# A change to a kernel

A Trainium2 kernel in raw Bass. Each change is traced through the code before it is run; then its result is given, and at the end why.

## The inputs

From the reference program:

~~~python
D_MODEL = 1024
BATCH = 1
SEQ = 256
DEPTH = 1
GRID_W = 64
CTX_LEN = 256
MIX_W = D_MODEL
POOL_W = MIX_W // 2
SSM_W = MIX_W - POOL_W
POOL_WINDOWS = (2, 4, 8, 16)
POOL_GROUPS = len(POOL_WINDOWS)
POOL_GW = POOL_W // POOL_GROUPS
SSM_GROUP = 16
SSM_GROUPS = SSM_W // SSM_GROUP
SSM_STATE = 64
N_EXPERTS = 32
N_EXPERT_GROUPS = 4
EXPERTS_PER_GROUP = N_EXPERTS // N_EXPERT_GROUPS
TOP_K = 2
D_EXPERT = D_MODEL // 2
ROUTE_BLOCK = 128
EPS = 1e-6
DT_MIN = 0.001
DT_MAX = 0.1
N_MOD = 6
kernel_name = "hybrid_pool_s5_moe_prefix_dit"
_drawn_inputs = setup_inputs
def setup_inputs(seed: int = 0) -> dict:
    key = jax.random.key(seed)
    ks = jax.random.split(key, 32)
    nrm = lambda k, shape, s: jax.random.normal(k, shape, jnp.float32) * s
    D = D_MODEL
    G, P, I = SSM_GROUPS, SSM_STATE, SSM_GROUP
    a_im_init = jnp.broadcast_to(math.pi * jnp.arange(P, dtype=jnp.float32), (DEPTH, 2, G, P))
    return {
        "x": nrm(ks[0], (BATCH, SEQ, D), 1.0),
        "c": nrm(ks[1], (BATCH, D), 1.0),
        "ctx": nrm(ks[2], (BATCH, CTX_LEN, D), 1.0),
        "c_ctx": nrm(ks[3], (D,), 1.0),
        "w_mod": nrm(ks[4], (DEPTH, D, N_MOD * D), 0.5 * D ** -0.5),
        "b_mod": nrm(ks[5], (DEPTH, N_MOD * D), 0.02),
        "g_mix": 1.0 + nrm(ks[6], (DEPTH, D), 0.02),
        "g_ffn": 1.0 + nrm(ks[7], (DEPTH, D), 0.02),
        "w_in": nrm(ks[8], (DEPTH, D, MIX_W), D ** -0.5),
        "w_out": nrm(ks[9], (DEPTH, MIX_W, D), MIX_W ** -0.5),
        "w_pool": nrm(ks[10], (DEPTH, POOL_GROUPS, POOL_GW, POOL_GW), POOL_GW ** -0.5),
        "s_pool": 1.0 + nrm(ks[11], (DEPTH, POOL_W), 0.02),
        "ssm_a_re": -0.5 + nrm(ks[12], (DEPTH, 2, G, P), 0.01),
        "ssm_a_im": a_im_init + nrm(ks[13], (DEPTH, 2, G, P), 0.01),
        "ssm_log_dt": jax.random.uniform(ks[14], (DEPTH, 2, G), jnp.float32, math.log(DT_MIN), math.log(DT_MAX)),
        "ssm_b_re": nrm(ks[15], (DEPTH, 2, G, P, I), (2 * I) ** -0.5),
        "ssm_b_im": nrm(ks[16], (DEPTH, 2, G, P, I), (2 * I) ** -0.5),
        "ssm_c_re": nrm(ks[17], (DEPTH, 2, G, I, P), (2 * P) ** -0.5),
        "ssm_c_im": nrm(ks[18], (DEPTH, 2, G, I, P), (2 * P) ** -0.5),
        "ssm_d": nrm(ks[19], (DEPTH, SSM_W), 1.0),
        "w_glu": nrm(ks[20], (DEPTH, SSM_W, SSM_W), SSM_W ** -0.5),
        "b_glu": nrm(ks[21], (DEPTH, SSM_W), 0.02),
        "w_router": nrm(ks[22], (D, N_EXPERTS), D ** -0.5),
        "b_router": nrm(ks[23], (N_EXPERTS,), 0.01),
        "w_gate": nrm(ks[24], (DEPTH, N_EXPERTS, D, D_EXPERT), D ** -0.5),
        "w_up": nrm(ks[25], (DEPTH, N_EXPERTS, D, D_EXPERT), D ** -0.5),
        "w_down": nrm(ks[26], (DEPTH, N_EXPERTS, D_EXPERT, D), D_EXPERT ** -0.5),
        "g_final": 1.0 + nrm(ks[27], (D,), 0.02),
    }
def setup_inputs(seed=0):
    import zlib
    import numpy as np
    out = dict(_drawn_inputs(seed))
    spreads = {}
    factors = {'ctx': 47.864,
     'c_ctx': 29.344,
     'g_mix': 3.061,
     's_pool': 3.651,
     'ssm_a_re': 62.56,
     'ssm_a_im': 19.977,
     'ssm_log_dt': 27.597,
     'ssm_b_re': 24.272,
     'ssm_b_im': 29.68,
     'ssm_c_re': 58.885,
     'ssm_c_im': 23.416,
     'b_glu': 46.817,
     'g_final': 9.646,
     'g_ffn': 4.044}
    for name, (base, spread) in spreads.items():
        noise = np.random.default_rng([zlib.crc32(name.encode()), seed]).standard_normal(out[name].shape)
        drawn = base * np.exp(spread * noise) if base else spread * noise
        out[name] = __import__('jax').numpy.asarray(drawn.astype(out[name].dtype))
    for name, factor in factors.items():
        out[name] = (out[name] * factor).astype(out[name].dtype)
    return out
~~~

## The kernel

This version passes the check below. Parts that the changes do not touch are left out, as marked.

~~~python
import itertools
from contextlib import ExitStack
import numpy as np
import concourse.bass as bass
from concourse import mybir
ALU = mybir.AluOpType
ACT = mybir.ActivationFunctionType
AX = mybir.AxisListType
F32 = mybir.dt.float32
I32 = mybir.dt.int32
P = 128
GRID = 64
WINDOWS = (2, 4, 8, 16)
L = 8
SG = 16
SLOTS = 32
BIG = 65536.0
HUGE = 1e30
EPS = 1e-6
MAGIC = 12582912.0
TWO_PI = 6.283185307179586
PI_A = 6.28125
PI_B = float(np.float32(int((TWO_PI - PI_A) * 2 ** 21) / 2 ** 21))
PI_C = float(np.float32(TWO_PI - PI_A - PI_B))
C_ID, C_UP, C_ONE, C_IOTA, C_STACK, C_COLS = 0, 128, 256, 384, 512, 544
V_C, V_CC, V_GM, V_GF, V_SP, V_D, V_BG, V_B2, V_A = 0, 8, 16, 24, 32, 36, 40, 44, 52
V_COLS = V_A + 3 * 32
def shape_constants():
    k = np.zeros((P, C_COLS), np.float32)
    k[:, C_ID:C_ID + P] = np.eye(P)
    k[:, C_UP:C_UP + P] = np.triu(np.ones((P, P)), 1)
    k[:, C_ONE:C_ONE + P] = 1.0
    k[:, C_IOTA:C_IOTA + 4 * SLOTS] = np.arange(4 * SLOTS) % SLOTS
    k[:, C_STACK:C_STACK + 32] = np.tile(np.eye(32), (4, 1))
    return k
def pooling_matrices():
    t = np.arange(P)
    m = np.zeros((P, len(WINDOWS), P), np.float32)
    for g, w in enumerate(WINDOWS):
        row, at = t // GRID, t % GRID
        lo, hi = np.maximum(at - w // 2, 0), np.minimum(at + w // 2, GRID)
        inside = (row[:, None] == row[None, :]) & (at[:, None] >= lo[None, :]) & (at[:, None] < hi[None, :])
        m[:, g] = inside / (hi - lo)[None, :].astype(np.float32) - np.eye(P)
    return m.reshape(P, -1)
def hybrid_block(nc, x, ctx, w_mod, columns, ssm_bc, b_mod_rows, w_in, w_out, w_pool, w_glu, w_router, b_router,
                 w_gate, w_up, w_down, g_final, consts, pool_consts, out):
    D = x.shape[2]
    KD = D // P
    T = x.shape[1]
    NT = T // P
    NE = w_router.shape[1]
    NGRP = 4
    EPG = NE // NGRP
    F = w_gate.shape[3]
    FC = F // P
    NC = T // L
    DG = 32
    GP = 16
    with ExitStack() as stack:
        def sb(name, floats, dt=F32):
            return stack.enter_context(nc.sbuf_tensor(name, [P, floats], dt))
        sems = {}
        def S(name):
            if name not in sems:
                sems[name] = stack.enter_context(nc.semaphore(name))
            return sems[name]
        wts = sb("wts", 2 * 12288)
        ra = sb("ra", 8192)
# ... lines 69 to 77 left out
        sil = sb("sil", KD * 32)
# ... lines 79 to 82 left out
        ms, rstd, mhalf = small[:, 0:4], small[:, 4:8], small[:, 8:9]
        ms2, rstd2 = small[:, 12:16], small[:, 16:20]
        ps = stack.enter_context(nc.psum_tensor("ps", [P, 8, 512], F32))
# ... lines 86 to 93 left out
        ST = wts[:, 4096:12288].rearrange("p (h d r g m) -> p h d r g m", h=2, d=2, r=2, g=8)
        WBs = wts[:, 12288:16384].rearrange("p (k n) -> p k n", k=KD)
        WBp = wts[:, 16384:20480].rearrange("p (k n) -> p k n", k=KD)
        TT = wts[:, 4096:8192].rearrange("p (t n) -> p t n", t=L)
        E = wts[:, 20480:20992]
# ... lines 99 to 108 left out
        SS = wts[:, 20480:24576]
        HP = ra[:, 2048:4096].rearrange("p (r g c) -> p r g c", r=2, g=DG)
        SA = rc[:, :].rearrange("p (d r g s j) -> p d r g s j", d=2, r=2, g=GP, s=L)
        MO = rc[:, :].rearrange("p (d r g n) -> p d r g n", d=2, r=2, g=GP)
        Br = cb[:, 0:1024].rearrange("p (d r g j) -> p d r g j", d=2, r=2, g=GP)
        CT = cb[:, 1024:2048].rearrange("p (d r g j) -> p d r g j", d=2, r=2, g=GP)
        BC = cb[:, 0:2048]
# ... lines 116 to 120 left out
        KS = cb[:, 2048:3072].rearrange("p (d q s j) -> p d q s j", d=2, q=4, s=L)
        KT = ra[:, 2048:3072].rearrange("p (d n) -> p d n", d=2)
        modrow = mr[:, :].rearrange("p (r n) -> p r n", r=3)
        LP = lam[:, :].rearrange("p (k r g) -> p k r g", k=9, r=2)
        PW = ps[:, 7, :].rearrange("p (d r g s) -> p d r g s", d=2, r=2, g=GP)
        LPv = LP.rearrange("p k r (d g) -> p d r g k", d=2)
        silc = sil[:, :].rearrange("p (k m) -> p k m", k=KD)
        MC = mcol[:, :].rearrange("p (v k q) -> p v k q", v=6, k=KD)
# ... lines 129 to 132 left out
        G = rc[:, 2048:3072].rearrange("p (q t c) -> p q t c", q=4, t=L)
# ... lines 134 to 138 left out
        gfb = r2[:, 0:1024]
        A2b = rc[:, 0:1024]
        x2 = rc[:, 6144:8192].rearrange("p (t d) -> p t d", t=NT)
        xn2 = ra[:, 0:2048].rearrange("p (t d) -> p t d", t=NT)
# ... lines 143 to 150 left out
        oS = cb[:, 0:2048].rearrange("p (n d) -> p n d", n=4)
        PT = cb[:, 2592:2848].rearrange("p (t n) -> p t n", t=NT)
        Pm = cb[:, 2848:3104].rearrange("p (t e s) -> p t e s", t=NT, e=4)
        PG = cb[:, 3104:3360].rearrange("p (t e s) -> p t e s", t=NT, e=4)
        rt = cb[:, 2048:4096]
        NCOL = 4 * NE + 4
# ... lines 157 to 165 left out
        def tv(n):
            return vt[:, V_A + 32 * n:V_A + 32 * n + 32] if n <= T_LDT else tmpv[:, n, :]
# ... lines 168 to 189 left out
        TURNS = (0, 1, 4, 5, 2, 3, 10, 11, 6, 7, 12, 13, 8, 9, 14, 15)
        SA_ORDER = ((0, 0), (1, 0), (0, 1), (1, 1))
        KK_BANK = (6, 0)
        S_BANK = (4, 5, 7)
        u_dram = nc.dram_tensor("u_scratch", [P, 2048], F32).ap()
        row_dram = nc.dram_tensor("row_scratch", [2, 2048], F32).ap()
        block = stack.enter_context(nc.Block())
        def gu_load(eng, b, e, half, which="gate up"):
            at = slice(4 * F * half, 4 * F * half + 4 * F)
            for name, dst, src in (("gate", Wg, w_gate), ("up", Wu, w_up)):
                if name in which:
                    eng.dma_start(dst[b].rearrange("p k f -> p (k f)")[:, at],
                                  src[0, e].rearrange("(p k) f -> p (k f)", k=KD)[:, at]).then_inc(S(f"gu_in{b}{half}"), 16)
        def down_load(eng, four, half, which=range(4)):
            at = slice(2 * D * half, 2 * D * half + 2 * D)
            for j in which:
                eng.dma_start(Wd[j].rearrange("p k d -> p (k d)")[:, at],
                              w_down[0, four(j)].rearrange("(p k) d -> p (k d)", k=FC)[:, at]).then_inc(S(f"down_in{half}"), 16)
        def down_load_one(eng, four, f):
            for j in range(4):
                eng.dma_start(Wd[j][:, f, :], w_down[0, four(j)].rearrange("(p k) d -> p k d", k=FC)[:, f, :]).then_inc(S(f"down_one{f}"), 16)
        def store(eng, t, h):
            eng.dma_start(out[0, t * P:(t + 1) * P, 512 * h:512 * (h + 1)],
                          xn2[:, t, 512 * h:512 * (h + 1)]).then_inc(S("out_done"), 16)
        @block.sync
        def _(sp):
# ... lines 216 to 230 left out
            def mod_chunk(r, k):
                n = r * KD + k
                if r == 1:
                    sp.wait_ge(S("mod_used"), {8: 3, 9: 8, 10: 2}.get(n, n - 2))
                sp.dma_start(wm[n % 3], w_mod[0, k * P:(k + 1) * P, 2048 * r:2048 * (r + 1)]).then_inc(S(f"wmod_in{n % 3}"), 16)
            def last_third(j, gate):
                cols = slice(2048 * 2 + D * gate, 2048 * 2 + D * gate + D)
                sp.dma_start(wm2[j].rearrange("p (a n) -> p a n", a=2),
                             w_mod[0, 2 * j * P:2 * (j + 1) * P, cols].rearrange("(a p) n -> p a n", a=2)).then_inc(S(f"wblock_in{j}"), 16)
# ... lines 240 to 266 left out
            sp.wait_ge(S("gff_row"), 16)
            sp.dma_start(gffb, row_dram[1:2, 0:D].broadcast_to([P, D])).then_inc(S("gff_in"), 16)
            sp.wait_ge(S("pool_mm"), 1)
            last_third(3, 0)
            sp.wait_ge(S("mod1_row"), 16)
            sp.dma_start(ra[:, 6144:8192], row_dram[0:1].broadcast_to([P, 2048])).then_inc(S("g1_in"), 16)
            sp.dma_start(sh2c, row_dram[0, D:2 * D].rearrange("(p k) -> p k", k=KD)).then_inc(S("sh2c_in"), 16)
            sp.wait_ge(S("pool_mm"), 2)
# ... lines 275 to 297 left out
            down_load(sp, lambda j: j, 0, (2,))
            sp.wait_ge(S("ss2_ready"), NT)
            down_load(sp, lambda j: j, 1, (3,))
            sp.wait_ge(S("h2_rows"), 2 * NT)
            down_load(sp, lambda j: j, 1, (2,))
            def second_two(i):
                for b in range(2):
                    for half in range(2):
                        sp.wait_ge(S("gu_half"), 8 * i + 2 * b + half + 1)
                        gu_load(sp, b, (4 * i + 2 + b) % NE, half)
            def downs(i, half):
                sp.wait_ge(S("down_mm" if half else "down_half"), 4 * i if half else i)
                down_load(sp, lambda j: (4 * i + j) % NE, half)
            def next_two(i):
                for b in range(2):
                    for half in range(2):
                        sp.wait_ge(S("gu_half"), 8 * i + 4 + 2 * b + half + 1)
                        gu_load(sp, b, (4 * i + 4 + b) % NE, half)
            second_two(0)
            next_two(0)
            sp.wait_ge(S("passes_ready"), 1)
            last_four = sp.value_load(pairs[0:1, 0:1], min_val=NE // 4 - 1, max_val=NE - 1)
            with sp.Fori(1, last_four) as i:
                downs(i, 0)
                downs(i, 1)
                second_two(i)
                next_two(i)
            downs(last_four, 0)
            second_two(last_four)
            sp.wait_ge(S("down_mm"), 4 * last_four)
            for f in (2, 3):
                down_load_one(sp, lambda j: (4 * last_four + j) % NE, f)
            for t in range(NT):
                sp.wait_ge(S("fin_ready"), 2 * t + 1)
                store(sp, t, 0)
            sp.wait_ge(S("out_done"), 16 * 2 * NT)
        @block.gpsimd
        def _(gp):
            gp.memset(cb[:, 2048:4096], 0.0).then_inc(S("cb_zero"), 1)
            gp.wait_ge(S("mhalf_set"), 1)
            for t in range(4):
                gp.wait_ge(S("ss_ready"), t + 1)
                gp.tensor_scalar(ms[:, t:t + 1], ms[:, t:t + 1], 1.0 / D, EPS, ALU.mult, ALU.add).then_inc(S("ms_ready"), 1)
                gp.wait_ge(S("ms_ready"), t + 1)
                gp.tensor_tensor(rstd[:, t:t + 1], ms[:, t:t + 1], mhalf, ALU.pow).then_inc(S("rstd_ready"), 1)
            steps = [0]
            def step(ins):
                steps[0] += 1
                ins.then_inc(S("pw_step"), 1)
                gp.wait_ge(S("pw_step"), steps[0])
# ... lines 348 to 391 left out
            def mod_bias(gate):
                gp.wait_ge(S("mod2_used"), KD * gate + KD)
                for n in range(2):
                    j = 2 * gate + n
                    a = acc[32 * j:32 * j + 1, 512 * j:512 * j + 512]
                    gp.tensor_tensor(a, a, modrow[32 * j:32 * j + 1, 2, :], ALU.add).then_inc(S("mod2_sum"), 1)
                    gp.wait_ge(S("mod2_sum"), j + 1)
            gp.wait_ge(S("bmod_in"), 16)
            mod_bias(0)
            mod_bias(1)
            gp.dma_start(brb, b_router.rearrange("(a d) -> a d", a=1).broadcast_to([P, NE])).then_inc(S("br_in"), 16)
            for t in range(2 * NT):
                if t == NT:
                    gp.dma_start(gfb, g_final.rearrange("(a d) -> a d", a=1).broadcast_to([P, D])).then_inc(S("gf_in"), 16)
                gp.wait_ge(S("ss2_ready" if t < NT else "ss3_ready"), t % NT + 1)
                gp.tensor_scalar(ms2[:, t:t + 1], ms2[:, t:t + 1], 1.0 / D, EPS, ALU.mult, ALU.add).then_inc(S("ms2_ready"), 1)
                gp.wait_ge(S("ms2_ready"), t + 1)
                gp.tensor_tensor(rstd2[:, t:t + 1], ms2[:, t:t + 1], mhalf, ALU.pow).then_inc(S("rstd2_ready"), 1)
                if t == NT - 1:
                    gp.wait_ge(S("gate_mm"), 1)
                    gp.wait_ge(S("passes_ready"), 1)
                    gp.memset(oS, 0.0).then_inc(S("zeroed"), 1)
                    gp.memset(PT, 0.0).then_inc(S("zeroed"), 1)
        @block.tensor
        def _(pe):
            def mod_chunk(r, k, bank):
                n = r * KD + k
                if k == 0:
                    pe.wait_ge(S("bmod_in"), 16)
                    for j in range(4):
                        pe.matmul(ps[32 * j:32 * j + 32, bank, :], ones[32 * j:32 * j + 1, 0:32],
                                  modrow[32 * j:32 * j + 1, r, :], start=True, stop=False)
                w = wm[n % 3] if r else wm0[k]
                if r:
                    pe.wait_ge(S(f"wmod_in{n % 3}"), 16 * ((n - KD) // 3 + 1))
                else:
                    pe.wait_ge(S(f"wblock_in{k}"), 16)
                for j in range(4):
                    mm = pe.matmul(ps[32 * j:32 * j + 32, bank, :], silc[:, k, :], w[:, 512 * j:512 * j + 512],
                                   start=False, stop=(k == KD - 1))
                mm.then_inc(S("mod_used"), 1)
            def mod_turn(r, bank):
                pe.wait_ge(S("modrow"), r + 1)
                for b in range(4):
                    mm = pe.transpose(ps[:, bank, 128 * b:128 * b + 128], modrow[:, r, 128 * b:128 * b + 128], ident)
                mm.then_inc(S("mod_t"), 1)
# ... lines 438 to 452 left out
            def turn_x(k):
                if k >= 2:
                    pe.wait_ge(S("xt_copy"), k - 1)
                for t in range(4):
                    mm = pe.transpose(ps[:, 5 + k % 2, 128 * t:128 * t + 128], xc[:, t, P * k:P * k + P], ident)
                mm.then_inc(S("x_t"), 1)
# ... lines 459 to 504 left out
            def turn_kernels():
                pe.wait_ge(S("ks_ready"), 1)
                for d in range(2):
                    for q in range(4):
                        mm = pe.transpose(ps[:, d, 128 * q:128 * q + 128], KS[:, d, q].rearrange("p s j -> p (s j)"), ident)
                    mm.then_inc(S("kt_t"), 1)
# ... lines 511 to 528 left out
            def u_pool(t, ks):
                for k in ks:
                    mm = pe.matmul(ps[:, t, :], hT[:, k, 256 + P * t:256 + P * t + P], WBp[:, k, :],
                                   start=(k == 0), stop=(k == KD - 1))
                if k == KD - 1:
                    mm.then_inc(S("u_pool_mm"), 1)
# ... lines 535 to 596 left out
            def mix_pool(n, ks=range(4)):
                for k in ks:
                    mm = pe.matmul(ps[:, n, :], cat[:, k, P * (n // 2):P * (n // 2) + P],
                                   wo_pool[:, k, 512 * (n % 2):512 * (n % 2) + 512], start=(k == 0), stop=False)
                return mm
# ... lines 602 to 626 left out
            def modulation(gate):
                pe.wait_ge(S("mod2_sum"), 2 * gate + 2)
                for h in range(2):
                    j = 2 * gate + h
                    mm = pe.matmul(ps[:, 6 + h, :], ones, acc[:, 512 * j:512 * j + 512], start=True, stop=True)
                return mm
# ... lines 633 to 645 left out
            def start_outputs(t):
                pe.wait_ge(S("x2_ready"), t + 1)
                for n in (2 * t, 2 * t + 1):
                    mm = pe.matmul(ps[:, n, :], ident, x2[:, t, 512 * (n % 2):512 * (n % 2) + 512], start=True, stop=False,
                                   skip_group_check=True)
                if t == NT - 1:
                    mm.then_inc(S("outs_started"), 1)
            def turn_rows(t, half):
                pe.wait_ge(S("xa_ready"), 1 if t == 0 else 2 + half)
                for k in range(4 * half, 4 * half + 4):
                    mm = pe.transpose(ps[:, 4 + 2 * t + half, 128 * (k % 4):128 * (k % 4) + 128],
                                      hn[t][:, P * k:P * k + P], ident)
                mm.then_inc(S("xa_t"), 1)
            def logits(t):
                for k in range(KD):
                    if t == 0 or k < 4:
                        pe.wait_ge(S("xat_act"), 2 if t == 0 else 3)
                    else:
                        pe.wait_ge(S("xat_dve"), 1)
                    mm = pe.matmul(ps[:, 4 + t, 0:NE], xaT[:, t, k, :], wrt[:, k, :], start=(k == 0), stop=(k == KD - 1))
                mm.then_inc(S("logit_mm"), 1)
            pe.wait_ge(S("wo_ssm_in"), 16)
            for n in range(4):
                for k in range(4):
# ... lines 670 to 673 left out
                    if n == 0 and k == 3:
                        pe.wait_ge(S("a2b_ready"), 1)
                        pe.wait_ge(S("shift_prod"), 1)
                        pe.matmul(ps[:, 6, 0:NE], ones, cpart, start=True, stop=True).then_inc(S("shift_mm"), 1)
                    if n == 3 and k == 1:
                        turn_rows(0, 0)
# ... lines 680 to 691 left out
            pe.wait_ge(S("chosen"), 1)
            counts = ps[:, 5, 0:4 * NE]
            pe.matmul(counts[:, 0:2 * NE], upper, msk.rearrange("p t e -> p (t e)"), start=True, stop=False, skip_group_check=True)
            pe.matmul(counts[:, 2 * NE:4 * NE], ones, msk.rearrange("p t e -> p (t e)"), start=False, stop=True,
                      skip_group_check=True).then_inc(S("count_mm"), 1)
            BANKS = (6, 7, 4, 5)
            GATHER = (6, 7, 5, 6)
            def gather(r):
                for k in (2 * r, 2 * r + 1):
                    for t in range(NT):
                        o = ps[:, GATHER[r], 256 * (k % 2):256 * (k % 2) + 256].rearrange("p (e t s) -> p t e s", e=4, t=NT)[:, t]
                        mm = pe.matmul(o, h2P[:, t, k, :], Pm[:, t], start=True, stop=True, skip_group_check=True)
                mm.then_inc(S("gather_mm"), 1)
            def scatter(h, stop=False):
                for t in range(NT):
                    mm = pe.matmul(ps[:, 2 * t + h, :], PT[:, t, :], oS[:, 2 * h + t, :], start=False, stop=stop, skip_group_check=True)
                return mm
            pe.wait_ge(S("g2_ready"), 1)
            pe.wait_ge(S("slots"), 1)
            pe.wait_ge(S("h2_rows"), NT)
            gather(0)
            gather(1)
            def gate_up(i, j):
# ... lines 715 to 717 left out
                for k in range(KD):
                    if k % 4 == 0:
                        pe.wait_ge(S(f"gu_in{b}{k // 4}"), 64 * i + 32 * (j // 2) + 32)
                    if j == 0 and k == 0:
                        pe.wait_ge(S("out_copy"), 4 * i + 3)
                    if j == 0 and k % 2 == 0:
                        pe.wait_ge(S("xm_ready"), 4 * i + k // 2 + 1)
# ... lines 725 to 729 left out
                    if j == 0 and k == 3:
                        pe.wait_ge(S("out_copy"), 4 * i + 4)
                        pe.wait_ge(S("h2_rows"), 2 * NT)
                        gather(2)
                        gather(3)
            def turn_hidden(i, j):
                pe.wait_ge(S("gu_copy"), 4 * i + j + 1)
                if j >= 2:
                    pe.wait_ge(S("hid_ready"), 4 * i + j - 1)
                for f in range(FC):
                    mm = pe.transpose(ps[:, 6 + j % 2, P * f:P * f + P], gu[:, j % 2, P * f:P * f + P], ident)
                mm.then_inc(S("hid_turn"), 1)
            def turn_gates(i):
                pe.wait_ge(S("gates"), i + 1)
                pe.wait_ge(S("gu_copy"), 4 * i + 4)
                for t in range(NT):
                    mm = pe.transpose(ps[:, 5, P * t:P * t + P], PG[:, t].rearrange("p e s -> p (e s)"), ident)
                mm.then_inc(S("pt_turn"), 1)
            def down(i, last):
                pe.wait_ge(S("hid_ready"), 4 * i + 4)
                for f in range(FC):
                    if last and f >= 2:
                        pe.wait_ge(S(f"down_one{f}"), 64)
                    elif f % 2 == 0:
                        pe.wait_ge(S(f"down_in{f // 2}"), 64 * i + 64)
                    for n in range(4):
                        h, t = n // 2, n % 2
                        if f == 0 and n == 3:
                            pe.wait_ge(S("pt_copy"), i + 2)
                        for j in range(4):
                            mm = pe.matmul(ps[32 * j:32 * j + 32, BANKS[n], :], hid[:, j, f, SLOTS * t:SLOTS * t + SLOTS],
                                           Wd[j][:, f, 512 * h:512 * h + 512], start=(f == 0), stop=(f == FC - 1),
                                           skip_group_check=True)
                        if f == 1 and n == 3:
                            mm.then_inc(S("down_half"), 1)
                        if f == FC - 1:
                            mm.then_inc(S("down_mm"), 1)
            def four(i, last):
                gate_up(i, 0)
                gate_up(i, 1)
                turn_hidden(i, 0)
                gate_up(i, 2)
                turn_hidden(i, 1)
                gate_up(i, 3)
                pe.wait_ge(S("out_copy"), 4 * i + 4)
                pe.wait_ge(S("pt_copy"), i + 1)
                scatter(0)
                turn_hidden(i, 2)
                turn_hidden(i, 3)
                scatter(1)
                turn_gates(i)
                down(i, last)
                if not last:
                    pe.wait_ge(S("slots"), i + 2)
                    for r in range(2):
                        pe.wait_ge(S("out_copy"), 4 * i + 5 + r)
                        gather(r)
            four(0, False)
            pe.wait_ge(S("passes_ready"), 1)
            last_four = pe.value_load(pairs[0:1, 0:1], min_val=NE // 4 - 1, max_val=NE - 1)
            with pe.Fori(1, last_four) as i:
                four(i, False)
            four(last_four, True)
            pe.wait_ge(S("out_copy"), 4 * last_four + 6)
            pe.wait_ge(S("pt_copy"), last_four + 2)
            scatter(0, True)
            pe.wait_ge(S("out_copy"), 4 * last_four + 8)
            for t in range(NT):
                pe.matmul(ps[:, 2 * t + 1, :], PT[:, t, :], oS[:, 2 + t, :], start=False, stop=True,
                          skip_group_check=True).then_inc(S("y_ready"), 1)
        @block.scalar
        def _(act):
            act.wait_ge(S("vec_in"), 16)
            act.wait_ge(S("sil_zero"), 1)
            act.activation(tv(T_DT), tv(T_LDT), ACT.Exp).then_inc(S("dt_ready"), 1)
            act.wait_ge(S("adt_ready"), 1)
            act.activation(tv(T_MAG), tv(T_ADT), ACT.Exp).then_inc(S("mag_ready"), 1)
            act.wait_ge(S("ang_ready"), 1)
            act.activation(tv(T_SIN), tv(T_ANG), ACT.Sin)
            act.activation(tv(T_SHF), tv(T_ANG), ACT.Sin, scale=0.5).then_inc(S("sin_ready"), 1)
# ... lines 810 to 812 left out
            for t in range(4):
                act.wait_ge(S(f"x_in{t}"), 16)
                if t:
                    act.wait_ge(S("ss_ready"), t)
                act.activation(ut[:, 0:1024], xc[:, t, :], ACT.Square, accum_out=ms[:, t:t + 1]).then_inc(S("ss_ready"), 1)
            for t in range(4):
                act.wait_ge(S("rstd_ready"), t + 1)
                act.mul(xc[:, t, :], xc[:, t, :], rstd[:, t:t + 1]).then_inc(S("xn_ready"), 1)
            act.wait_ge(S("bc_in"), 16)
            act.wait_ge(S("cb_zero"), 1)
# ... lines 823 to 828 left out
            def copy_st(at):
                n = TURNS[at]
                act.wait_ge(S("sa_t"), at + 1)
                act.copy(ST[:, n // 2 % 2, n // 8, n // 4 % 2, 4 * (n % 2):4 * (n % 2) + 4, :],
                         ps[:, at % 2, :].rearrange("p (g m) -> p g m", g=4)).then_inc(S("st_copy"), 1)
            def copy_xt(k):
                act.wait_ge(S("x_t"), k + 1)
                act.activation(hT[:, k, :], ps[:, 5 + k % 2, :], ACT.Copy, scale=vt[:, V_GM + k:V_GM + k + 1]).then_inc(S("xt_copy"), 1)
# ... lines 837 to 844 left out
            def mod_rows(r, bank):
                act.wait_ge(S("mod_used"), KD * (r + 1))
                act.copy(modrow[:, r, :], ps[:, bank, :]).then_inc(S("modrow"), 1)
            def mod_columns(bank):
                act.wait_ge(S("mod_t"), 1)
                v = ps[:, bank, :].rearrange("p (b j m) -> p j b m", b=4, j=4)
                o = mcol[:, 0:32].rearrange("p (j b q) -> p j b q", j=4, b=4)
                for j in (2, 3):
                    mm = act.activation(o[:, j], v[:, j, :, 0:2], ACT.Identity, bias=ones[:, 0:1])
                mm.then_inc(S("mod_col"), 1)
                for j in (0, 1):
                    mm = act.copy(o[:, j], v[:, j, :, 0:2])
                mm.then_inc(S("mod_col"), 1)
# ... lines 858 to 870 left out
            def u_evacuate(q):
                act.wait_ge(S("u_ssm_mm"), q + 1)
                for h in range(2):
                    mm = act.copy(UTs[:, q // 2, :, q % 2, h, :], ps[:, 4 + q % 2, 256 * h:256 * h + 256].rearrange("p (c s) -> p s c", s=L))
                mm.then_inc(S("u_ssm_ev"), 1)
                if q % 2:
                    act.wait_ge(S("u_ssm_ev"), q + 1)
                    at = slice(1024 * (q // 2), 1024 * (q // 2) + 1024)
                    act.dma_start(u_dram[:, at], ut[:, at]).then_inc(S(f"u_out{q // 2}"), 16)
# ... lines 880 to 900 left out
            def toeplitz(ts):
                for t in ts:
                    if t:
                        act.dma_start(TT[0:SG * t, t, :], KT[SG * (L - 1 - t):SG * (L - 1), 0, :]).then_inc(S("toep_in"), 16)
                    act.dma_start(TT[SG * t:P, t, :], KT[0:SG * (L - t), 1, :]).then_inc(S("toep_in"), 16)
# ... lines 906 to 917 left out
            def up_copy(t):
                act.wait_ge(S("u_pool_mm"), t + 1)
                act.copy(uP[:, t, :], ps[:, t, :]).then_inc(S("uP_copy"), 1)
# ... lines 921 to 943 left out
            def square(t):
                act.wait_ge(S("x2_ready"), t + 1)
                act.activation(ra[:, 4096:5120], x2[:, t, :], ACT.Square, accum_out=ms2[:, t:t + 1]).then_inc(S("ss2_ready"), 1)
            def take_rows(t, half):
                act.wait_ge(S("xa_t"), 2 * t + half + 1)
                act.copy(xaT[:, t, 4 * half:4 * half + 4, :],
                         ps[:, 4 + 2 * t + half, :].rearrange("p (k q) -> p k q", k=4)).then_inc(S("xat_act"), 1)
# ... lines 951 to 953 left out
            take_rows(1, 0)
            act.wait_ge(S("ss2_ready"), 1)
            square(1)
            act.wait_ge(S("logits"), NT)
# ... lines 958 to 960 left out
            GATHER = (6, 7, 5, 6)
            def take_gathered(n, r):
                act.wait_ge(S("gather_mm"), n + r + 1)
                act.copy(xm[:, 2 * r:2 * r + 2], ps[:, GATHER[r], :].rearrange("p (k e s) -> p k e s", k=2, e=4)).then_inc(S("xm_ready"), 1)
            def take_gate_up(i, j):
                act.wait_ge(S("gu_half"), 8 * i + 2 * j + 2)
                act.copy(gu[:, j % 2, :].rearrange("p (f q) -> p q f", f=FC),
                         ps[:, 4 + j % 2, :].rearrange("p (q f) -> p q f", f=FC)).then_inc(S("gu_copy"), 1)
            def silu(i, j):
                act.wait_ge(S("hid_turn"), 4 * i + j + 1)
                act.activation(silg[:, j % 2], ps[:, 6 + j % 2, :].rearrange("p (f n) -> p f n", f=FC)[:, :, 0:2 * SLOTS],
                               ACT.Silu).then_inc(S("silg_ready"), 1)
            def four(i):
                take_gathered(4 * i, 2)
                take_gathered(4 * i, 3)
                take_gate_up(i, 0)
                take_gate_up(i, 1)
                silu(i, 0)
                take_gate_up(i, 2)
                silu(i, 1)
                take_gate_up(i, 3)
                silu(i, 2)
                silu(i, 3)
                act.wait_ge(S("pt_turn"), i + 1)
                act.copy(PT, ps[:, 5, 0:T].rearrange("p (t n) -> p t n", t=NT)).then_inc(S("pt_copy"), 1)
            for r in range(2):
                take_gathered(0, r)
# ... lines 988 to 992 left out
            act.wait_ge(S("passes_ready"), 1)
            last_four = act.value_load(pairs[0:1, 0:1], min_val=NE // 4 - 1, max_val=NE - 1)
            with act.Fori(1, last_four) as i:
                four(i)
                for r in range(2):
                    take_gathered(4 * i + 4, r)
            four(last_four)
            for t in range(NT):
                act.wait_ge(S("y_ready"), t + 1)
                if t:
                    act.wait_ge(S("ss3_ready"), t)
                act.activation(ra[:, 4096:5120], ps[:, 2 * t:2 * t + 2, :].rearrange("p a n -> p (a n)"), ACT.Square,
                               accum_out=ms2[:, 2 + t:3 + t]).then_inc(S("ss3_ready"), 1)
            for t in range(NT):
                act.wait_ge(S("fin_ready"), 2 * t + 2)
                store(act, t, 1)
            act.wait_ge(S("out_done"), 16 * 2 * NT)
        @block.vector
        def _(dve):
            chain = [0]
            def link(ins):
                chain[0] += 1
                ins.then_inc(S("dve_link"), 1)
                dve.wait_ge(S("dve_link"), chain[0])
            def tt(o, a, b, op):
                return dve.tensor_tensor(o, a, b, op)
            dve.memset(sil[:, :], 0.0).then_inc(S("sil_zero"), 1)
            dve.memset(mhalf, -0.5).then_inc(S("mhalf_set"), 1)
            dve.wait_ge(S("vec_in"), 16)
            link(dve.tensor_scalar(tv(T_ARE), tv(T_ARE), -1e-4, None, ALU.min))
            dve.wait_ge(S("dt_ready"), 1)
            tt(tv(T_ADT), tv(T_ARE), tv(T_DT), ALU.mult).then_inc(S("adt_ready"), 1)
            link(tt(tv(T_TH), tv(T_AIM), tv(T_DT), ALU.mult))
            link(dve.tensor_scalar(tv(T_K), tv(T_TH), 1.0 / TWO_PI, MAGIC, ALU.mult, ALU.add))
            link(dve.tensor_scalar(tv(T_K), tv(T_K), -MAGIC, None, ALU.add))
            for part in (PI_A, PI_B, PI_C):
                link(dve.scalar_tensor_tensor(tv(T_TH), tv(T_K), -part, tv(T_TH), ALU.mult, ALU.add))
# ... lines 1030 to 1101 left out
            def take_kernels(d):
                dve.wait_ge(S("kk_mm"), d + 1)
                dve.tensor_copy(KS[:, d].rearrange("p q s j -> p (q s j)"), ps[:, KK_BANK[d], :]).then_inc(S("ks_copy"), 1)
# ... lines 1105 to 1121 left out
            def half(v, h):
                return v.rearrange("p n (x h g) -> p n x h g", x=4, h=2)[:, :, :, h, :]
            def factor(v, h, n):
                return v.rearrange("p (x h g) -> p x h g", x=4, h=2)[:, :, h, :].unsqueeze(1).broadcast_to([P, n, 4, 8])
# ... lines 1126 to 1152 left out
            def pair(v):
                return v.rearrange("p n (r g) -> p n r g", r=2)
# ... lines 1155 to 1183 left out
            def mod_sum(k, gate):
                dve.wait_ge(S(f"wblock_in{k // 2}"), 16 * (gate + 2))
                w = silc[:, k, 0:1]
                src = wm2[k // 2][:, D * (k % 2):D * (k % 2) + D]
                dst = acc[:, D * gate:D * gate + D]
                if k == 0:
                    dve.tensor_scalar(dst, src, w, None, ALU.mult).then_inc(S("mod2_used"), 1)
                else:
                    dve.wait_ge(S("mod2_used"), KD * gate + k)
                    dve.scalar_tensor_tensor(dst, src, w, dst, ALU.mult, ALU.add).then_inc(S("mod2_used"), 1)
# ... lines 1194 to 1219 left out
            def residual(t, at, n):
                tmp = g1x[t][:, at:at + n]
                v = ps[:, 2 * t:2 * t + 2, :].rearrange("p a n -> p (a n)")[:, at:at + n]
                link(tt(tmp, v, g1b[:, at:at + n], ALU.mult))
                return tt(x2[:, t, at:at + n], x2[:, t, at:at + n], tmp, ALU.add)
            def rows(t, half):
                dve.wait_ge(S("rstd2_ready"), t + 1)
                ks = slice(4 * half, 4 * half + 4)
                dve.scalar_tensor_tensor(h2P[:, t, ks].rearrange("p k q -> p q k"), hn[t].rearrange("p (q k) -> p q k", k=KD)[:, :, ks],
                                         rstd2[:, t:t + 1], sh2b.rearrange("p (q k) -> p q k", k=KD)[:, :, ks],
                                         ALU.mult, ALU.add).then_inc(S("h2_rows"), 1)
            def scaled(t, at, n):
                tt(hn[t][:, at:at + n], x2[:, t, at:at + n], A2b[:, at:at + n], ALU.mult).then_inc(S("xa_ready"), 1)
            def logit(t):
                dve.wait_ge(S("rstd2_ready"), t + 1)
                dve.wait_ge(S("shift_copy"), 1)
                dve.wait_ge(S("logit_mm"), t + 1)
                dve.scalar_tensor_tensor(lg[:, t], ps[:, 4 + t, 0:NE], rstd2[:, t:t + 1], cvec, ALU.mult, ALU.add).then_inc(S("logits"), 1)
            dve.wait_ge(S("a2b_ready"), 1)
            dve.wait_ge(S("g1_in"), 16)
# ... lines 1240 to 1268 left out
            def first_best(dst, score, rank, n):
                link(dve.tensor_reduce(best, score, AX.X, ALU.max))
                for t in range(NT):
                    ins = dve.scalar_tensor_tensor(dst[:, t], score[:, t], best[:, t:t + 1], rank, ALU.is_equal, ALU.mult)
                link(ins)
                link(dve.tensor_reduce(best, dst, AX.X, ALU.max))
                link(tt(dst, dst, best.unsqueeze(2).broadcast_to([P, NT, n]), ALU.is_equal))
# ... lines 1276 to 1291 left out
            def columns(v, at):
                return v[:, :, at].unsqueeze(3).broadcast_to([P, NT, 4, SLOTS])
# ... lines 1294 to 1296 left out
            dve.wait_ge(S("gate_mm"), 1)
            tt(Pm, iota4, columns(posx, slice(0, 4)), ALU.is_equal).then_inc(S("slots"), 1)
            link(dve.tensor_reduce(best[:, 0:1], ps[:, 5, 2 * NE:4 * NE], AX.X, ALU.max))
            link(dve.tensor_scalar(best[:, 1:2], best[:, 0:1], float(SLOTS), None, ALU.is_gt))
            for n in (2, 3):
                link(dve.tensor_scalar(pcount, best[:, 0:1], float(SLOTS * n), None, ALU.is_gt))
                link(tt(best[:, 1:2], best[:, 1:2], pcount, ALU.add))
            dve.tensor_scalar(pairs[:, 0:1], best[:, 1:2], float(NE // 4), float(NE // 4 - 1), ALU.mult, ALU.add).then_inc(S("passes_ready"), 1)
            rows(0, 1)
            rows(1, 1)
# ... lines 1307 to 1314 left out
            BANKS = (6, 7, 4, 5)
            def four_slots(i, last):
                tt(PG, iota4, columns(posx, bass.ds(4 * i, 4)), ALU.is_equal).then_inc(S("onehot"), 1)
                if not last:
                    dve.wait_ge(S("gather_mm"), 4 * i + 4)
                    tt(Pm, iota4, columns(posx, bass.ds(4 * i + 4, 4)), ALU.is_equal).then_inc(S("slots"), 1)
                dve.wait_ge(S("onehot"), i + 1)
                tt(PG, PG, columns(wx, bass.ds(4 * i, 4)), ALU.mult).then_inc(S("gates"), 1)
            def four_hidden(i):
                for j in range(4):
                    dve.wait_ge(S("silg_ready"), 4 * i + j + 1)
                    tt(hid[:, j], silg[:, j % 2], ps[:, 6 + j % 2, :].rearrange("p (f n) -> p f n", f=FC)[:, :, 2 * SLOTS:4 * SLOTS],
                       ALU.mult).then_inc(S("hid_ready"), 1)
            def four_out(i):
                for n in range(4):
                    dve.wait_ge(S("down_mm"), 4 * i + n + 1)
                    tt(oS[:, n, :], ps[:, BANKS[n], :], g2b[:, 512 * (n // 2):512 * (n // 2) + 512], ALU.mult).then_inc(S("out_copy"), 1)
            dve.sem_inc(S("out_copy"), 4)
            dve.wait_ge(S("g2_ready"), 1)
            with dve.Fori(0, last_four) as i:
                four_slots(i, False)
                four_hidden(i)
                four_out(i)
            four_slots(last_four, True)
            four_hidden(last_four)
            four_out(last_four)
            dve.wait_ge(S("gf_in"), 16)
            for t in range(NT):
                dve.wait_ge(S("rstd2_ready"), 3 + t)
                for h in range(2):
                    c0 = slice(512 * h, 512 * h + 512)
                    dve.scalar_tensor_tensor(xn2[:, t, c0], ps[:, 2 * t + h, :], rstd2[:, 2 + t:3 + t], gfb[:, c0],
                                             ALU.mult, ALU.mult).then_inc(S("fin_ready"), 1)
_AS_THEY_COME = ("x", "ctx", "w_mod", "w_in", "w_out", "w_pool", "w_glu", "w_router", "b_router", "w_gate", "w_up",
                 "w_down", "g_final")
_ORDER = ("x", "ctx", "w_mod", "columns", "ssm_bc", "b_mod_rows", "w_in", "w_out", "w_pool", "w_glu", "w_router",
          "b_router", "w_gate", "w_up", "w_down", "g_final", "constants", "pooling")
def lay_out(inputs):
    a = {n: np.asarray(v) for n, v in inputs.items()}
    r = {n: np.ascontiguousarray(a[n]) for n in _AS_THEY_COME}
    def by_state(v):
        return v.reshape(2, 16, 2, 64).transpose(2, 3, 0, 1).reshape(P, 32)
    cols = [a[n].reshape(-1, P).T for n in ("c", "c_ctx", "g_mix", "g_ffn", "s_pool", "ssm_d", "b_glu")]
    cols.append(a["b_mod"].reshape(6, -1, P)[4].T)
# ... lines 1359 to 1369 left out
def kernel(**inputs):
# ... lines 1371 to 1374 left out
    for name, a in lay_out(inputs).items():
        arrays[f"in_{name}"] = a
        args.append(nc.dram_tensor(f"in_{name}", a.shape, mybir.dt.from_np(a.dtype), kind="ExternalInput").ap())
    shape = inputs["x"].shape
    args.append(nc.dram_tensor("out_x", shape, F32, kind="ExternalOutput").ap())
# ... lines 1380 to 1383 left out
~~~

## The check

Each version is built for the chip and then run in the instruction-level simulator with its race detector on. The run must end, and the outputs must be finite and agree with the reference within bounds. A version can fail by a data race, a semaphore race, a deadlock, NaN or inf, wrong values, a read of memory that it has not written, or a refusal by the build. The simulator fills memory that was never written with NaN and refuses most reads of bytes that still belong to an earlier tile.

## Change 1, to the kernel above

~~~diff
--- before.py
+++ after.py
@@ -1,4 +1,5 @@
 import itertools
+import math
 from contextlib import ExitStack
 import numpy as np
 import concourse.bass as bass
@@ -53,7 +54,9 @@
     EPG = NE // NGRP
     F = w_gate.shape[3]
     FC = F // P
+    ROOT_D = float(math.isqrt(D))
     NC = T // L
+    assert ROOT_D * ROOT_D == D
     DG = 32
     GP = 16
     with ExitStack() as stack:
@@ -319,22 +322,22 @@
             last_four = sp.value_load(pairs[0:1, 0:1], min_val=NE // 4 - 1, max_val=NE - 1)
             with sp.Fori(1, last_four) as i:
                 downs(i, 0)
+                second_two(i)
                 downs(i, 1)
-                second_two(i)
                 next_two(i)
+            second_two(last_four)
             downs(last_four, 0)
-            second_two(last_four)
             sp.wait_ge(S("down_mm"), 4 * last_four)
             for f in (2, 3):
                 down_load_one(sp, lambda j: (4 * last_four + j) % NE, f)
-            for t in range(NT):
-                sp.wait_ge(S("fin_ready"), 2 * t + 1)
-                store(sp, t, 0)
+            for h in range(2):
+                sp.wait_ge(S("fin_ready"), h + 1)
+                store(sp, 1, h)
             sp.wait_ge(S("out_done"), 16 * 2 * NT)
         @block.gpsimd
         def _(gp):
             gp.memset(cb[:, 2048:4096], 0.0).then_inc(S("cb_zero"), 1)
-            gp.wait_ge(S("mhalf_set"), 1)
+            gp.wait_ge(S("consts_set"), 2)
             for t in range(4):
                 gp.wait_ge(S("ss_ready"), t + 1)
                 gp.tensor_scalar(ms[:, t:t + 1], ms[:, t:t + 1], 1.0 / D, EPS, ALU.mult, ALU.add).then_inc(S("ms_ready"), 1)
@@ -400,10 +403,8 @@
             mod_bias(0)
             mod_bias(1)
             gp.dma_start(brb, b_router.rearrange("(a d) -> a d", a=1).broadcast_to([P, NE])).then_inc(S("br_in"), 16)
-            for t in range(2 * NT):
-                if t == NT:
-                    gp.dma_start(gfb, g_final.rearrange("(a d) -> a d", a=1).broadcast_to([P, D])).then_inc(S("gf_in"), 16)
-                gp.wait_ge(S("ss2_ready" if t < NT else "ss3_ready"), t % NT + 1)
+            for t in range(NT):
+                gp.wait_ge(S("ss2_ready"), t + 1)
                 gp.tensor_scalar(ms2[:, t:t + 1], ms2[:, t:t + 1], 1.0 / D, EPS, ALU.mult, ALU.add).then_inc(S("ms2_ready"), 1)
                 gp.wait_ge(S("ms2_ready"), t + 1)
                 gp.tensor_tensor(rstd2[:, t:t + 1], ms2[:, t:t + 1], mhalf, ALU.pow).then_inc(S("rstd2_ready"), 1)
@@ -412,6 +413,12 @@
                     gp.wait_ge(S("passes_ready"), 1)
                     gp.memset(oS, 0.0).then_inc(S("zeroed"), 1)
                     gp.memset(PT, 0.0).then_inc(S("zeroed"), 1)
+            gp.dma_start(gfb, g_final.rearrange("(a d) -> a d", a=1).broadcast_to([P, D])).then_inc(S("gf_in"), 16)
+            for t in range(NT):
+                gp.wait_ge(S("ss2_ready"), NT + t + 1)
+                gp.tensor_scalar(ms2[:, 2 + t:3 + t], ms2[:, 2 + t:3 + t], float(D * EPS), None, ALU.add).then_inc(S("ms2_ready"), 1)
+                gp.wait_ge(S("ms2_ready"), NT + t + 1)
+                gp.tensor_tensor(rstd2[:, 2 + t:3 + t], ms2[:, 2 + t:3 + t], mhalf, ALU.pow).then_inc(S("rstd2_ready"), 1)
         @block.tensor
         def _(pe):
             def mod_chunk(r, k, bank):
@@ -695,6 +702,7 @@
             pe.matmul(counts[:, 2 * NE:4 * NE], ones, msk.rearrange("p t e -> p (t e)"), start=False, stop=True,
                       skip_group_check=True).then_inc(S("count_mm"), 1)
             BANKS = (6, 7, 4, 5)
+            TILE_ORDER = (0, 2, 1, 3)
             GATHER = (6, 7, 5, 6)
             def gather(r):
                 for k in (2 * r, 2 * r + 1):
@@ -702,10 +710,9 @@
                         o = ps[:, GATHER[r], 256 * (k % 2):256 * (k % 2) + 256].rearrange("p (e t s) -> p t e s", e=4, t=NT)[:, t]
                         mm = pe.matmul(o, h2P[:, t, k, :], Pm[:, t], start=True, stop=True, skip_group_check=True)
                 mm.then_inc(S("gather_mm"), 1)
-            def scatter(h, stop=False):
+            def scatter(h):
                 for t in range(NT):
-                    mm = pe.matmul(ps[:, 2 * t + h, :], PT[:, t, :], oS[:, 2 * h + t, :], start=False, stop=stop, skip_group_check=True)
-                return mm
+                    pe.matmul(ps[:, 2 * t + h, :], PT[:, t, :], oS[:, 2 * h + t, :], start=False, stop=False, skip_group_check=True)
             pe.wait_ge(S("g2_ready"), 1)
             pe.wait_ge(S("slots"), 1)
             pe.wait_ge(S("h2_rows"), NT)
@@ -752,7 +759,7 @@
                         pe.wait_ge(S(f"down_one{f}"), 64)
                     elif f % 2 == 0:
                         pe.wait_ge(S(f"down_in{f // 2}"), 64 * i + 64)
-                    for n in range(4):
+                    for n in (TILE_ORDER if last else range(4)):
                         h, t = n // 2, n % 2
                         if f == 0 and n == 3:
                             pe.wait_ge(S("pt_copy"), i + 2)
@@ -790,17 +797,16 @@
             with pe.Fori(1, last_four) as i:
                 four(i, False)
             four(last_four, True)
-            pe.wait_ge(S("out_copy"), 4 * last_four + 6)
             pe.wait_ge(S("pt_copy"), last_four + 2)
-            scatter(0, True)
-            pe.wait_ge(S("out_copy"), 4 * last_four + 8)
-            for t in range(NT):
-                pe.matmul(ps[:, 2 * t + 1, :], PT[:, t, :], oS[:, 2 + t, :], start=False, stop=True,
+            for at, n in enumerate(TILE_ORDER):
+                h, t = n // 2, n % 2
+                pe.wait_ge(S("out_copy"), 4 * last_four + 5 + at)
+                pe.matmul(ps[:, 2 * t + h, :], PT[:, t, :], oS[:, n, :], start=False, stop=True,
                           skip_group_check=True).then_inc(S("y_ready"), 1)
         @block.scalar
         def _(act):
             act.wait_ge(S("vec_in"), 16)
-            act.wait_ge(S("sil_zero"), 1)
+            act.wait_ge(S("consts_set"), 2)
             act.activation(tv(T_DT), tv(T_LDT), ACT.Exp).then_inc(S("dt_ready"), 1)
             act.wait_ge(S("adt_ready"), 1)
             act.activation(tv(T_MAG), tv(T_ADT), ACT.Exp).then_inc(S("mag_ready"), 1)
@@ -998,14 +1004,19 @@
                     take_gathered(4 * i + 4, r)
             four(last_four)
             for t in range(NT):
-                act.wait_ge(S("y_ready"), t + 1)
+                act.wait_ge(S("y_ready"), 2 * t + 2)
                 if t:
-                    act.wait_ge(S("ss3_ready"), t)
+                    act.wait_ge(S("ss2_ready"), NT + t)
                 act.activation(ra[:, 4096:5120], ps[:, 2 * t:2 * t + 2, :].rearrange("p a n -> p (a n)"), ACT.Square,
-                               accum_out=ms2[:, 2 + t:3 + t]).then_inc(S("ss3_ready"), 1)
-            for t in range(NT):
-                act.wait_ge(S("fin_ready"), 2 * t + 2)
-                store(act, t, 1)
+                               accum_out=ms2[:, 2 + t:3 + t]).then_inc(S("ss2_ready"), 1)
+            act.wait_ge(S("rstd2_ready"), NT + 1)
+            act.wait_ge(S("gf_scaled"), 1)
+            for h in range(2):
+                v = xn2[:, 0, 512 * h:512 * h + 512]
+                act.mul(v, v, rstd2[:, 2:3]).then_inc(S("fin_act"), 1)
+            for h in range(2):
+                act.wait_ge(S("fin_act"), h + 1)
+                store(act, 0, h)
             act.wait_ge(S("out_done"), 16 * 2 * NT)
         @block.vector
         def _(dve):
@@ -1016,8 +1027,8 @@
                 dve.wait_ge(S("dve_link"), chain[0])
             def tt(o, a, b, op):
                 return dve.tensor_tensor(o, a, b, op)
-            dve.memset(sil[:, :], 0.0).then_inc(S("sil_zero"), 1)
-            dve.memset(mhalf, -0.5).then_inc(S("mhalf_set"), 1)
+            dve.memset(sil[:, :], 0.0).then_inc(S("consts_set"), 1)
+            dve.memset(mhalf, -0.5).then_inc(S("consts_set"), 1)
             dve.wait_ge(S("vec_in"), 16)
             link(dve.tensor_scalar(tv(T_ARE), tv(T_ARE), -1e-4, None, ALU.min))
             dve.wait_ge(S("dt_ready"), 1)
@@ -1325,9 +1336,9 @@
                     dve.wait_ge(S("silg_ready"), 4 * i + j + 1)
                     tt(hid[:, j], silg[:, j % 2], ps[:, 6 + j % 2, :].rearrange("p (f n) -> p f n", f=FC)[:, :, 2 * SLOTS:4 * SLOTS],
                        ALU.mult).then_inc(S("hid_ready"), 1)
-            def four_out(i):
-                for n in range(4):
-                    dve.wait_ge(S("down_mm"), 4 * i + n + 1)
+            def four_out(i, order=range(4)):
+                for at, n in enumerate(order):
+                    dve.wait_ge(S("down_mm"), 4 * i + at + 1)
                     tt(oS[:, n, :], ps[:, BANKS[n], :], g2b[:, 512 * (n // 2):512 * (n // 2) + 512], ALU.mult).then_inc(S("out_copy"), 1)
             dve.sem_inc(S("out_copy"), 4)
             dve.wait_ge(S("g2_ready"), 1)
@@ -1337,14 +1348,17 @@
                 four_out(i)
             four_slots(last_four, True)
             four_hidden(last_four)
-            four_out(last_four)
+            four_out(last_four, (0, 2, 1, 3))
             dve.wait_ge(S("gf_in"), 16)
             for t in range(NT):
-                dve.wait_ge(S("rstd2_ready"), 3 + t)
-                for h in range(2):
-                    c0 = slice(512 * h, 512 * h + 512)
-                    dve.scalar_tensor_tensor(xn2[:, t, c0], ps[:, 2 * t + h, :], rstd2[:, 2 + t:3 + t], gfb[:, c0],
-                                             ALU.mult, ALU.mult).then_inc(S("fin_ready"), 1)
+                dve.wait_ge(S("y_ready"), 2 * t + 2)
+                dve.scalar_tensor_tensor(xn2[:, t, :], ps[:, 2 * t:2 * t + 2, :].rearrange("p a n -> p (a n)"), ROOT_D, gfb,
+                                         ALU.mult, ALU.mult).then_inc(S("gf_scaled"), 1)
+            dve.wait_ge(S("rstd2_ready"), 2 * NT)
+            dve.wait_ge(S("gf_scaled"), NT)
+            for h in range(2):
+                v = xn2[:, 1, 512 * h:512 * h + 512]
+                dve.tensor_scalar(v, v, rstd2[:, 3:4], None, ALU.mult).then_inc(S("fin_ready"), 1)
 _AS_THEY_COME = ("x", "ctx", "w_mod", "w_in", "w_out", "w_pool", "w_glu", "w_router", "b_router", "w_gate", "w_up",
                  "w_down", "g_final")
 _ORDER = ("x", "ctx", "w_mod", "columns", "ssm_bc", "b_mod_rows", "w_in", "w_out", "w_pool", "w_glu", "w_router",
~~~

### Trace

1. Hunks in order.
 - `import math`, `ROOT_D`, assert on D.
 - Sync: inside the loop `second_two(i)` moves before `downs(i, 1)`; after the loop `second_two(last_four)` moves before `downs(last_four, 0)`. Stores become tile 1, h=0,1, on `fin_ready`.
 - GpSimd: `consts_set` 2 replaces `mhalf_set`. The final statistics wait on `ss2_ready` and use ms2/rstd2 columns 2 and 3 with `D * EPS`. The gfb DMA moves out of the loop.
 - Tensor: `TILE_ORDER` (0,2,1,3) in the last `down`; `scatter` loses `stop`; the final four matmuls each wait on `out_copy` and increment `y_ready`.
 - Scalar: `consts_set` 2; Square waits `y_ready` 2t+2 and increments `ss2_ready`; two muls on xn2 tile 0 (`fin_act`) and two stores.
 - Vector: both memsets increment `consts_set`; `four_out` takes an order; xn2 gets PSUM × ROOT_D × gfb (`gf_scaled`); tile 1 is then scaled by rstd2 column 3 (`fin_ready`).

2. Constants. D=1024, isqrt gives 32 and 32·32=1024, so the assert holds. Old scale: (ss/1024+EPS)^-0.5. New: (ss+1024·EPS)^-0.5 = old/32, times 32. The result is the same up to rounding, and the values stay finite because the pow input is positive.

3. Sync order: can the new order block? Trip i=1: `downs(1,0)` waits `down_half` 1, from down(0). `second_two(1)` waits `gu_half` 9..12, from gate_up(1,0) and gate_up(1,1). Those need only the weights loaded by `next_two(0)`. No printed gate_up wait names `down_in`, though a few gate_up lines are left out. Then `downs(1,1)` waits `down_mm` 4, already met by down(0). PE reaches down(1) f=2 with `down_in1` 128, issued by then. `next_two(1)` waits `gu_half` 13..16, whose weights came from `second_two(1)`. A middle trip i is the same with `down_half` i, `gu_half` 8i+1..8i+8 and `down_mm` 4i.

4. Last trip, with NE=32 and last_four=L. `second_two(L)` waits 8L+1..8L+4, from gate_up(L,0..1), whose loads came from the previous `next_two`. `downs(L,0)` then waits `down_half` L, and the f=2,3 loads wait `down_mm` 4L. PE's down(L) needs these after all its gate_ups. No cycle, and each overwrite keeps its own wait.

5. `consts_set`: Vector alone adds 1+1, and both consumers wait for 2, the full count, so neither memset can be missed. Printed users of the old names are all replaced; an omitted use cannot be judged.

6. `ss2_ready`: Scalar alone increments it: square(0), square(1), then the two final Squares, reaching 4. Sync waits 2; GpSimd waits 1, 2, 3, 4; Scalar waits 1 before square(1) and 3 before the last Square. The final Squares follow both early ones on the same engine and wait for `y_ready`, which is far later. Value 3 cannot be reached by another increment. `ms2_ready` is waited at 3 and 4 after the third and fourth adds, and each pow follows its add's completion.

7. Last `down`: (h,t) for n=0,2,1,3, banks 6,4,7,5. Is bank 4 free at second place? turn_gates waited `gu_copy` 4L+4, so gate_up(2)'s copy out of bank 4 is complete. Banks 6 and 7 are free through `hid_ready` 4L+4. Bank 5 still comes last and keeps its `pt_copy` L+2 wait at n=3. `down_half` at n=3 remains the last matmul of f=1.

8. Does Vector follow the same order? `down_mm` 4L+1..4L+4 marks n=0,2,1,3, and `four_out(last_four, (0, 2, 1, 3))` waits 4L+at+1. At at=1 it reads bank 4 and writes oS[2]. The earlier reader of oS[2], scatter(1), precedes down(L) on PE, and matmuls complete in program order by the TensorE page. That closes the overwrite.

9. Final scatter. `sem_inc` gives `out_copy` 4; after position at the value is 4+4L+at+1 = 4L+5+at, exactly the wait. n=0→bank 0/oS0, n=2→bank 1/oS2, n=1→bank 2/oS1, n=3→bank 3/oS3. `y_ready` 2 means banks 0 and 1 are complete; 4 means banks 2 and 3. PT is guarded by `pt_copy` L+2. The dropped `stop` flag belonged only to the former final call of `scatter`; each final matmul still carries `stop=True`.

10. New simultaneous access. For t=0 Scalar waits `y_ready` 2, then reads banks 0 and 1 in Square. Vector waits `y_ready` 2, then reads banks 0 and 1 in `scalar_tensor_tensor`. Does anything order them? Vector also waits `gf_in`, from a DMA issued long before. Neither engine waits on the other here. The old code had Vector wait `rstd2_ready` 3+t, which followed the Square. So two reads of the same bank may overlap; t=1 repeats it on banks 2 and 3. The Trainium skill's PSUM page says reads against reads on one bank and quadrant raise a collision on the chip. For values in memory, two reads alter nothing. Whether the checker counts this pair is not settled by the printed text: its wording includes a bank conflict among unordered accesses. This one stays open.

11. PE against those readers: after `y_ready` 2, PE writes only banks 2 and 3, while the engines are on 0 and 1. At `y_ready` 4 PE is finished. No write meets a read.

12. xn2 is ra[:,0:2048]; the Square scratch is ra[:,4096:5120], disjoint. Vector now writes xn2 after `y_ready`, at which point every PE instruction for that tile is done, and the earlier gathers too. Scalar's copies before it fed that chain. Operands: one PSUM input, one SBUF input, fp32 immediate, widths 1024, 1024, 1024: legal, and residual already reads two banks in one Vector instruction.

13. Tile 0: Scalar waits `rstd2_ready` 3 and `gf_scaled` 1, so rstd2 column 2 and all of xn2[:,0] exist. Each mul touches 512 columns, and the stores wait `fin_act` 1 and 2. Tile 1: Vector waits `rstd2_ready` 4 and `gf_scaled` 2; Sync stores on `fin_ready` 1 and 2. GpSimd writing column 3 while Scalar reads column 2 touches other bytes. The gfb read is covered by `gf_in`.

14. Ending: four stores add 64 to `out_done`, and both waits ask 64, covering tiles 0 and 1, both halves. Scalar's wait for `rstd2_ready` 3 comes after both Squares are issued, so no circular wait.

15. Weighing. Order, counts, scaling and coverage agree at every printed place. The riskiest access is the paired read of banks 0–3 by Scalar and Vector. Against a writer it is closed by `dve.wait_ge(S("y_ready"), 2 * t + 2)`; reader against reader it is unordered. Should it be flagged, the failure would be class B. Since both are reads of settled data, the forecast leans to a pass, with that reservation.

Verdict before the run: it passes the check (chance of passing: 66 in 100).

### Result

The version failed with a data race.

~~~text
PsumBankConflict: PSUM bank conflict (core 0): Activation READ(ps) and the earlier DVE READ(ps) both use PSUM bank 0, partitions 0-31, and nothing orders them: the earlier instruction is DVE instruction #423 and engine Activation is only synchronized with DVE instructions through #420.
Prior Instruction I-3195 : DVE TensorScalarPtr wait:S[y_ready]>=2 out=[dt.float32@ra_set:[[8192, 128], [1, 1024]]] in=[dt.float32@ps_set:[[4096, 128], [1, 1024]], 32, dt.float32@r2_set:[[2048, 128], [1, 1024]]] op0=AluOpType.mult reverse0=False op1=AluOpType.mult reverse1=False apply_transpose=False is_tensor_scalar_addr=False is_scalar_tensor_tensor=True is_tensor_tensor_scan=False negate_second_output=False  update:S[gf_scaled]++1
Current Instruction I-2472 : ACT Activation wait:S[y_ready]>=2 out=[dt.float32@ra_set+4096:[[8192, 128], [1, 1024]], dt.float32@small_set+14:[[48, 128], [1, 1]]] in=[dt.float32@ps_set:[[4096, 128], [1, 1024]], 0, 1, 0] func=ActivationFunctionType.Square  update:S[ss2_ready]++1
  Fil
~~~

## Trying a fix

Step 10 found it: at t=0, DVE #423 and the Activation Square both wait `y_ready` 2 and read `ps` bank 0; Activation knows DVE only through #420. The message is cut. One reader must follow the other, on every tile: Vector should wait for `ss2_ready` NT+t+1.

~~~diff
--- before.py
+++ after.py
@@ -1352,5 +1352,5 @@
             dve.wait_ge(S("gf_in"), 16)
             for t in range(NT):
-                dve.wait_ge(S("y_ready"), 2 * t + 2)
+                dve.wait_ge(S("ss2_ready"), NT + t + 1)
                 dve.scalar_tensor_tensor(xn2[:, t, :], ps[:, 2 * t:2 * t + 2, :].rearrange("p a n -> p (a n)"), ROOT_D, gfb,
                                          ALU.mult, ALU.mult).then_inc(S("gf_scaled"), 1)
~~~

`ss2_ready` 3 and 4 mark the two final Squares, each behind `y_ready` 2t+2, so Vector's reads follow both PE's writes and Scalar's reads. While Vector reads banks 0 and 1, the second Square reads 2 and 3. No Square waits for `gf_scaled`, so no cycle arises, and no count changes. The remaining risk is a fault hidden behind this one, in the reordered loads or omitted lines; that weighs little. Chance of passing: 90 in 100.

The patched version passed the check.

The run confirms that waiting for `ss2_ready` 3, then 4, orders Vector's reads behind Scalar's on both tiles and that no second fault shows; the patched version was not run on a chip. The patch cures the fault at its source. It gives up the overlap of the Square and Vector's multiply on the same tile, but leaves that multiply free of `rstd2_ready`, as the change intended.

## Why change 1 failed

A wait that two engines share orders each of them after the producer, and neither after the other. Before the change `dve.wait_ge(S("rstd2_ready"), 3 + t)` protected these reads: that count comes from GpSimd's pow after `ss3_ready`, and so after the Square.

A chip can be harmed too, when the two reads overlap (not run): the Trainium skill's PSUM page counts ScalarE-read with VectorE-read on one bank and quadrant at once as a collision, measured, with error 1004 and mostly wrong read data.

The trace in hindsight. Step 10 found the exact pair and cited that reads against reads collide. It then let "two reads alter nothing" outweigh that rule.

Step 10 also says that the check's "wording includes a bank conflict among unordered accesses". That is false of the printed text, which names a data race and no bank conflict. The PSUM page was still reason enough to expect a failure: it says colliding readers mostly get wrong data, so unchanged memory is no defence.

Step 15 repeats the error by setting "reader against reader it is unordered" aside as a reservation and leaning to a pass.

The recounts in steps 6, 8, 9 and 14 hold.

To carry over. When a change adds, moves or loosens the wait of a PSUM access, read or write, check for each bank and quadrant that something still orders it against every other engine's access there. Reads by two engines at the same time collide as well, and a shared wait on the producing matmul does not order them.
